# Two-layer conditioned transformer trunk with grouped-query attention, pooling mixer, gated FFNs

A Trainium2 kernel in Tile, and a series of changes to it. Each change is traced through the code, then its result is given.

The kernel keeps 512 token rows in four resident tiles `x[t]`; layer 0 mixes them by attention over 512 tokens and 256 context rows, layer 1 by windowed pooling, and each layer ends in a gated feed-forward with a three-tap convolution. Each full-precision product in `mm3` is three matmuls on high and low parts made by `split`, where the scalar engine copies the high part and the vector engine subtracts. Sixty-four fixed 2 KiB slots hold large operands and are reused by address: `hT` in 0 to 15, the gated activations in 16 to 59, the conditioning row in 60 and 61, `cvt` in 62 and 63. Weights stream through `raw`, `whi` and `wlo`, short-lived rows share four "row" slots, and eight PSUM banks hold sums. Dependences drawn in the order of the code order every reader and writer of the same bytes.

## The inputs

The reference program's inputs, by name, type and shape:

~~~text
x: float32 [1, 512, 1024]
c: float32 [1, 1024]
ctx: float32 [1, 256, 1024]
c_ctx: float32 [1024]
w_mod: float32 [2, 1024, 6144]
b_mod: float32 [2, 6144]
g_pre_mix: float32 [2, 1024]
g_post_mix: float32 [2, 1024]
g_pre_ffn: float32 [2, 1024]
g_post_ffn: float32 [2, 1024]
w_qkv: float32 [1, 1024, 1536]
g_q: float32 [1, 128]
g_k: float32 [1, 128]
w_o: float32 [1, 1024, 1024]
w_pool: float32 [1, 4, 256, 256]
b_pool: float32 [1, 4, 256]
pool_scale: float32 [1, 1024]
w_up: float32 [2, 1024, 5632]
conv_w: float32 [2, 3, 2816]
conv_b: float32 [2, 2816]
w_down: float32 [2, 2816, 1024]
~~~

## The kernel

This version passes the check below.

~~~python
import math
from contextlib import ExitStack
import numpy as np
import concourse.bass as bass
import concourse.tile as tile
from concourse import mybir
from concourse._compat import with_exitstack
from concourse.masks import make_identity
F32 = mybir.dt.float32
F32R = mybir.dt.float32r
AF = mybir.ActivationFunctionType
ALU = mybir.AluOpType
AX = mybir.AxisListType
P = 128
D = 1024
SEQ = 512
CTX = 256
KT = D // P
TT = SEQ // P
CT = CTX // P
H = 8
KV = 2
GRP = H // KV
HD = 128
NK = SEQ + CTX
NKT = NK // P
DFF = 2816
FT = DFF // P
GRID_W = 64
THETA = 10000.0
EPS = 1e-6
SCALE = 1.0 / math.sqrt(HD)
WINDOWS = (2, 4, 8, 16)
HALO = 8
BW = 3 * P + 2 * HALO
NSLOT = 64
@with_exitstack
def trunk(ctx: ExitStack, tc: tile.TileContext, a, out: bass.AP):
    nc = tc.nc
    V, S, G, T = nc.vector, nc.scalar, nc.gpsimd, nc.tensor
    const = ctx.enter_context(tc.tile_pool(name="const", bufs=1))
    wp = ctx.enter_context(tc.tile_pool(name="wp", bufs=5))
    work = ctx.enter_context(tc.tile_pool(name="work", bufs=4))
    small = ctx.enter_context(tc.tile_pool(name="small", bufs=4))
    dram = ctx.enter_context(tc.tile_pool(name="dram", bufs=2, space=bass.MemoryType.DRAM))
    def psum_pool(name):
        return tc.tile_pool(name=name, bufs=1, space=bass.MemoryType.PSUM, reuse_waits="tile")
    banks = ExitStack()
    psum = banks.enter_context(psum_pool("psum0"))
    bank_ = [psum.tile([P, 512], F32, name=f"b{i}") for i in range(8)]
    def bank(i):
        return bank_[i]
    base = nc.bump_sbuf(NSLOT * 2048)[0]
    def place(name, i, shape, dt=F32R):
        return nc.alloc_sbuf_tensor_at(name, [P, *shape], dt, offset=base + int(i * 2048)).ap()
    def slots(name, i, n, dt=F32R):
        return place(name, i, (n, 512), dt)
    def flat(z):
        return z.rearrange("p a b -> p (a b)")
    def rows(name, i, n=2, dt=F32):
        return flat(slots(name, i, n, dt))
    def F(z):
        return z.bitcast(F32)
    ident = const.tile([P, P], F32, name="ident")
    make_identity(nc, ident)
    mhalf = const.tile([P, 8], F32, name="mhalf")
    G.memset(mhalf, -0.5)
    ones = const.tile([33, P], F32R, name="ones")
    one32 = slots("one32", 16, 1, F32)[:33, 0, :P]
    V.memset(one32, 1.0)
    V.tensor_copy(ones, one32)
    gcols = const.tile([P, 4, 2, KT], F32, name="gcols")
    bmod = const.tile([P, 2, 6, KT], F32, name="bmod")
    convc = const.tile([P, 2, FT, 4], F32, name="convc")
    mods = const.tile([P, 2, 6, KT], F32, name="mods")
    cmods = const.tile([P, 2, KT], F32, name="cmods")
    Acol = const.tile([P, 2, 2, KT], F32, name="Acol")
    Acx = const.tile([P, KT], F32, name="Acx")
    Gcol = const.tile([P, 2, 2, KT], F32, name="Gcol")
    scrow = rows("scrow", 60)
    Grow = const.tile([P, D], F32, name="Grow")
    cvt = slots("cvt", 62, 2, F32)
    h32 = const.tile([P, KT, P], F32, name="h32")
    x = [const.tile([P, D], F32, name=f"x{t}") for t in range(TT)]
    def mm3(ps, lhs, rhs, first, last):
        (lh, ll), (rh, rl) = lhs, rhs
        T.matmul(ps, lh, rh, start=first, stop=False)
        T.matmul(ps, lh, rl, start=False, stop=False)
        T.matmul(ps, ll, rh, start=False, stop=last)
    def split(hi, lo, src):
        S.copy(hi, src)
        V.tensor_sub(lo, src, F(hi))
    def load_raw(src):
        raw = wp.tile([P, 1024], F32, tag="raw", name="raw", bufs=2)
        nc.sync.dma_start(out=raw, in_=src)
        return raw
    def load_w(src, n, dst=None):
        raw = load_raw(src)
        if dst is None:
            hi = wp.tile([P, 1024], F32R, tag="whi", name="whi")
            lo = wp.tile([P, 1024], F32R, tag="wlo", name="wlo")
        else:
            hi, lo = dst
        split(hi, lo, raw)
        return tuple(z.rearrange("p (a b) -> p a b", a=n) for z in (hi, lo))
    def row_tile(name):
        return work.tile([P, D], F32, tag="row", name=name)
    def power(v, n):
        r = small.tile([P, 4], F32, tag="rr", name="rr")
        G.tensor_tensor(r[:, :n], v, mhalf[:, :n], op=ALU.pow)
        return r[:, :n]
    def rstd(ss, n, dim):
        v = small.tile([P, 4], F32, tag="rv", name="rv")
        V.tensor_scalar(v[:, :n], ss, 1.0 / dim, EPS, op0=ALU.mult, op1=ALU.add)
        return power(v[:, :n], n)
    HALVES = (slice(0, 512), slice(512, D))
    def rstd_halves(halves, junk):
        ss = small.tile([P, 2], F32, tag="ss2", name="ss2")
        v = small.tile([P, 2], F32, tag="rv2", name="rv2")
        for c in range(2):
            S.activation(junk[:, HALVES[c]], halves[c], AF.Square, accum_out=ss[:, c:c + 1])
        V.tensor_scalar(v[:, 0:1], ss[:, 0:1], 1.0 / D, EPS, op0=ALU.mult, op1=ALU.add)
        V.tensor_scalar(v[:, 1:2], ss[:, 1:2], 1.0 / D, v[:, 0:1], op0=ALU.mult, op1=ALU.add)
        return power(v[:, 1:2], 1)
    def rstd_row(src, junk):
        ss = small.tile([P, 1], F32, tag="ss", name="ss")
        S.activation(junk, src, AF.Square, accum_out=ss)
        return rstd(ss, 1, D)
    mjunk = rows("mjunk", 50)
    mraw = [None]
    def mod_chunk(i, v, j):
        raw = row_tile("mraw") if mraw[0] is None else mraw[0]
        nc.sync.dma_start(out=raw, in_=a["w_mod"][i, v, j])
        bias = bmod[:, i, v, j:j + 1]
        V.tensor_tensor_reduce(raw, raw, scrow, 1.0, bias, ALU.mult, ALU.add, mods[:, i, v, j:j + 1])
    def mod_vector(i, v, then=None):
        def last():
            mod_chunk(i, v, KT - 1)
            if then is not None:
                then()
        return [lambda j=j: mod_chunk(i, v, j) for j in range(KT - 1)] + [last]
    def gain_col(i, n):
        V.scalar_tensor_tensor(Acol[:, i, n, :], mods[:, i, 3 * n + 1, :], 1.0, gcols[:, n, i, :],
                               op0=ALU.add, op1=ALU.mult)
    def gate_col(i, n):
        V.tensor_mul(Gcol[:, i, n, :], mods[:, i, 3 * n + 2, :], gcols[:, 2 + n, i, :])
    def to_row(dst, col):
        d = dram.tile([KT, P], F32, tag="bounce", name="bounce")
        nc.sync.dma_start(out=d.rearrange("j p -> p j"), in_=col)
        nc.sync.dma_start(out=dst, in_=d.rearrange("j p -> (j p)").unsqueeze(0).broadcast_to([P, D]))
    bg = []
    def background(n):
        for _ in range(min(n, len(bg))):
            bg.pop(0)()
    hT = slots("hT", 0, 2 * KT)
    def h_ops(sl):
        return [(hT[:, k, sl], hT[:, KT + k, sl]) for k in range(KT)]
    def halves(z):
        return [z[:, c] for c in HALVES]
    def pre_norm(t, pair, xn, A, Bc):
        r = rstd_halves(halves(x[t]), xn)
        ps = [z.rearrange("p (j s) -> p j s", s=P) for z in pair]
        sl = slice(t * P, (t + 1) * P)
        for c in range(2):
            V.tensor_scalar(xn[:, HALVES[c]], x[t][:, HALVES[c]], r, None, op0=ALU.mult)
            for j in range(4):
                f = 4 * c + j
                T.transpose(ps[c][:, j, :], xn[:, f * P:(f + 1) * P], ident)
        for c in range(2):
            for j in range(4):
                f = 4 * c + j
                if c == 0:
                    V.tensor_scalar(h32[:, f, :], ps[c][:, j, :], A[:, f:f + 1], Bc[:, f:f + 1],
                                    op0=ALU.mult, op1=ALU.add)
                else:
                    S.activation(h32[:, f, :], ps[c][:, j, :], AF.Identity, bias=Bc[:, f:f + 1], scale=A[:, f:f + 1])
        for c in range(2):
            k = slice(4 * c, 4 * c + 4)
            split(hT[:, k, sl], hT[:, KT + 4 * c:KT + 4 * c + 4, sl], h32[:, k, :])
    def post_norm(y, junk, Gt, t):
        r = rstd_halves(y, junk)
        for c in range(2):
            V.scalar_tensor_tensor(y[c], y[c], r, Gt[:, HALVES[c]], op0=ALU.mult, op1=ALU.mult)
            V.tensor_add(x[t][:, HALVES[c]], x[t][:, HALVES[c]], y[c])
    def out_proj(tiles, order, lhs, src, nk, done, each, last=4):
        nb = nk // 2
        def block(t, c, kk, w):
            for k2 in range(2):
                k = 2 * kk + k2
                mm3(B2[t][c], lhs(k, t), (w[0][:, k2, :], w[1][:, k2, :]), k == 0, k == nk - 1)
        tail = []
        for c in range(2):
            for kk in range(nb):
                w = load_w(src(c, kk), 2)
                if c == 1 and kk >= nb - last:
                    tail.append((kk, w))
                else:
                    for t in (order if c == 0 and kk == 0 else tiles):
                        block(t, c, kk, w)
                each(c, kk)
        for t in tiles:
            for kk, w in tail:
                block(t, 1, kk, w)
            done(t)
    crow = row_tile("crow")
    nc.sync.dma_start(out=crow, in_=a["c"][0].broadcast_to([P, D]))
    S.activation(scrow, crow, AF.Silu)
    nc.sync.dma_start(out=bmod, in_=a["b_mod"])
    nc.sync.dma_start(out=gcols, in_=a["gcols"])
    cscrow = rows("cscrow", 48)
    mraws = [rows(f"mraw{n}", 54 + 2 * n) for n in range(3)]
    first = [(v, j) for j in range(KT) for v in range(2)]
    def first_load():
        n = len(KT * [0]) * 2 - len(first)
        v, j = first.pop(0)
        raw = mraws[n % 3]
        nc.sync.dma_start(out=raw, in_=a["w_mod"][0, v, j])
        bias = bmod[:, 0, v, j:j + 1]
        V.tensor_tensor_reduce(mjunk, raw, cscrow, 1.0, bias, ALU.mult, ALU.add, cmods[:, v, j:j + 1])
        V.tensor_tensor_reduce(raw, raw, scrow, 1.0, bias, ALU.mult, ALU.add, mods[:, 0, v, j:j + 1])
    ccrow = row_tile("ccrow")
    nc.sync.dma_start(out=ccrow, in_=a["c"][1].broadcast_to([P, D]))
    S.activation(cscrow, ccrow, AF.Silu)
    first_load()
    xnT = []
    for n in range(CT + TT):
        xn = rows(f"xn{n}", 16 + 2 * n)
        if n < CT:
            src = row_tile("cx")
            nc.sync.dma_start(out=src, in_=a["ctx"][n * P:(n + 1) * P, :])
        else:
            src = x[n - CT]
            nc.sync.dma_start(out=src, in_=a["x"][(n - CT) * P:(n - CT + 1) * P, :])
        r = rstd_row(src, xn)
        S.activation(xn, src, AF.Copy, scale=r)
        xnT.append(xn)
        if n % 2 == 1:
            first_load()
    cTs = [(slots(f"cT{n}", 44 + 2 * n, 2), slots(f"c32{n}", 52 + n, 1, F32)[:, 0, :CTX]) for n in range(2)]
    hh32 = h32.rearrange("p (n a) b -> p n (a b)", n=2)
    wkv = []
    for j in range(KT):
        while first and first[0][1] <= j:
            first_load()
        js = slice(j, j + 1)
        V.scalar_tensor_tensor(Acol[:, 0, 0, js], mods[:, 0, 1, js], 1.0, gcols[:, 0, 0, js], op0=ALU.add, op1=ALU.mult)
        V.scalar_tensor_tensor(Acx[:, js], cmods[:, 1, js], 1.0, gcols[:, 0, 0, js], op0=ALU.add, op1=ALU.mult)
        if j % 2 == 0:
            i = 28 + 2 * j
            wkv.append(load_w(a["w_qkv"][2, j // 2], 2, (rows(f"wkvh{j}", i, dt=F32R), rows(f"wkvl{j}", i + 2, dt=F32R))))
        f = slice(j * P, (j + 1) * P)
        for n in range(CT + TT):
            tp = bank(7)[:, n * P:(n + 1) * P] if n < CT else bank(6)[:, (n - CT) * P:(n - CT + 1) * P]
            T.transpose(tp, xnT[n][:, f], ident)
        cT, c32 = cTs[j % 2]
        h1 = hh32[:, j % 2, :]
        S.activation(h1, bank(6), AF.Identity, bias=mods[:, 0, 0, js], scale=Acol[:, 0, 0, js])
        S.activation(c32, bank(7)[:, :CTX], AF.Identity, bias=cmods[:, 0, js], scale=Acx[:, js])
        split(hT[:, j, :], hT[:, KT + j, :], h1)
        split(cT[:, 0, :CTX], cT[:, 1, :CTX], c32)
        w = (wkv[j // 2][0][:, j % 2, :], wkv[j // 2][1][:, j % 2, :])
        for n in range(CT + TT):
            if n < CT:
                lhs = [cT[:, z, n * P:(n + 1) * P] for z in range(2)]
            else:
                lhs = h_ops(slice((n - CT) * P, (n - CT + 1) * P))[j]
            mm3(bank(n), lhs, w, j == 0, j == KT - 1)
    rope = slots("rope", 44, 2, F32).rearrange("p c (t d) -> p c t d", d=HD)
    gqk = row_tile("gqk")
    ropeg = [slots(f"ropeg{n}", 56 + 2 * n, 2, F32).rearrange("p c (t d) -> p c t d", d=HD) for n in range(2)]
    def fold_rope():
        nc.sync.dma_start(out=rope, in_=a["rope"])
        nc.sync.dma_start(out=gqk[:, :HD], in_=a["g_q"].broadcast_to([P, HD]))
        nc.sync.dma_start(out=gqk[:, HD:2 * HD], in_=a["g_k"].broadcast_to([P, HD]))
        nc.sync.dma_start(out=convc, in_=a["conv"])
        for n in (1, 0):
            gv = gqk[:, n * HD:(n + 1) * HD]
            V.tensor_mul(ropeg[n][:, 0], rope[:, 0], gv.unsqueeze(1).broadcast_to([P, TT, HD]))
            for ax in range(2):
                for hf in range(2):
                    d0, d1 = ax * 64 + hf * 32, ax * 64 + (1 - hf) * 32
                    V.tensor_mul(ropeg[n][:, 1, :, d0:d0 + 32], rope[:, 1, :, d0:d0 + 32],
                                 gv[:, d1:d1 + 32].unsqueeze(1).broadcast_to([P, TT, 32]))
    def rotate(src, n, t, nh, t1, t2):
        cos, sin = ropeg[n][:, 0, t], ropeg[n][:, 1, t]
        V.tensor_mul(t1.rearrange("p (h d) -> p h d", d=HD), src.rearrange("p (h d) -> p h d", d=HD),
                     cos.unsqueeze(1).broadcast_to([P, nh, HD]))
        s4 = src.rearrange("p (y f d) -> p y f d", f=2, d=32)
        o4 = t2.rearrange("p (y f d) -> p y f d", f=2, d=32)
        r4 = sin.rearrange("p (x f d) -> p x f d", f=2, d=32)
        for hf in range(2):
            V.tensor_mul(o4[:, :, hf, :].rearrange("p (h x) d -> p h x d", x=2),
                         s4[:, :, 1 - hf, :].rearrange("p (h x) d -> p h x d", x=2),
                         r4[:, :, hf, :].unsqueeze(1).broadcast_to([P, nh, 2, 32]))
        V.tensor_add(t1, t1, t2)
    kvg = [place(f"kv{g}", 16 + 6 * g, (4, NK)) for g in range(KV)]
    kT = [[kvg[g][:, z, :] for z in range(2)] for g in range(KV)]
    vT = [[kvg[g][:, 2 + z, :].rearrange("p (n d) -> p n d", d=HD) for z in range(2)] for g in range(KV)]
    def do_kv(n):
        ps = bank(n)
        k = ps[:, :KV * HD]
        ssk = small.tile([P, 4], F32, tag="ssk", name="ssk")
        row = row_tile("kn")
        t1, t2, kn = (row[:, i * 256:(i + 1) * 256] for i in range(3))
        for h in range(KV):
            S.activation(kn[:, h * HD:(h + 1) * HD], k[:, h * HD:(h + 1) * HD], AF.Square, accum_out=ssk[:, h:h + 1])
        r = rstd(ssk[:, :KV], KV, HD)
        vi = TT + n if n < CT else n - CT
        for g in range(KV):
            split(vT[g][0][:, vi, :], vT[g][1][:, vi, :], ps[:, (KV + g) * HD:(KV + g + 1) * HD])
        if n < CT:
            for h in range(KV):
                V.scalar_tensor_tensor(kn[:, h * HD:(h + 1) * HD], k[:, h * HD:(h + 1) * HD], r[:, h:h + 1],
                                       gqk[:, HD:2 * HD], op0=ALU.mult, op1=ALU.mult)
        else:
            rotate(k, 1, n - CT, KV, t1, t2)
            for h in range(KV):
                S.activation(kn[:, h * HD:(h + 1) * HD], t1[:, h * HD:(h + 1) * HD], AF.Copy, scale=r[:, h:h + 1])
        for g in range(KV):
            T.transpose(ps[:, g * P:(g + 1) * P], kn[:, g * HD:(g + 1) * HD], ident)
        for g in range(KV):
            split(kT[g][0][:, vi * P:(vi + 1) * P], kT[g][1][:, vi * P:(vi + 1) * P], ps[:, g * P:(g + 1) * P])
    qT = [[slots(f"qT{c}{z}", 28 + 8 * c + 4 * z, 4) for z in range(2)] for c in range(KV)]
    pT = [[place(f"pT{n}{z}", 44 + 6 * n + 3 * z, (NKT, 256)) for z in range(2)] for n in range(2)]
    def q_mm(c, t, ps, ws, ks):
        for k in ks:
            hi, lo = ws[k // 2]
            mm3(ps, h_ops(slice(t * P, (t + 1) * P))[k], (hi[:, k % 2, :], lo[:, k % 2, :]), k == 0, k == KT - 1)
    def q_done(c, t, ps):
        ssq = small.tile([P, 4], F32, tag="ssq", name="ssq")
        row = row_tile("qr")
        t1, t2 = row[:, :512], row[:, 512:]
        for h in range(4):
            S.activation(t2[:, h * HD:(h + 1) * HD], ps[:, h * HD:(h + 1) * HD], AF.Square, accum_out=ssq[:, h:h + 1])
        r = rstd(ssq, 4, HD)
        rs = small.tile([P, 4], F32, tag="rs", name="rs")
        V.tensor_scalar(rs, r, SCALE, None, op0=ALU.mult)
        rotate(ps, 0, t, 4, t1, t2)
        for h in range(4):
            S.activation(t1[:, h * HD:(h + 1) * HD], t1[:, h * HD:(h + 1) * HD], AF.Copy, scale=rs[:, h:h + 1])
        for h in range(4):
            T.transpose(ps[:, h * P:(h + 1) * P], t1[:, h * HD:(h + 1) * HD], ident)
        hi, lo = (z[:, :, t * P:(t + 1) * P] for z in qT[c])
        split(hi, lo, ps.rearrange("p (h s) -> p h s", h=4))
    fold_rope()
    wq = [load_w(a["w_qkv"][0, kk], 2) for kk in range(4)]
    qbank = [6, 7, 6, 7]
    for t in range(TT):
        q_mm(0, t, bank(qbank[t]), wq, range(KT))
        if t == 0:
            for n in range(CT + TT):
                do_kv(n)
        q_done(0, t, bank(qbank[t]))
    mraw[0] = rows("mraw", 62)
    bg += mod_vector(0, 2, lambda: (gate_col(0, 0), to_row(Grow, Gcol[:, 0, 0, :])))
    bg += mod_vector(0, 3) + mod_vector(0, 4, lambda: gain_col(0, 1))
    banks.close()
    psum = banks.enter_context(psum_pool("psum1"))
    sc_ps = [psum.tile([P, 1024], F32, name=f"sc{i}") for i in range(2)]
    tp_ps = [psum.tile([P, 512], F32, name=f"tp{i}") for i in range(2)]
    inner = ExitStack()
    psum = inner.enter_context(psum_pool("psum1q"))
    q1_ps = [psum.tile([P, 512], F32, name=f"q1{i}") for i in range(2)]
    heads = [(g, t, hh) for g in range(KV) for t in range(TT) for hh in range(GRP)]
    p_of = {}
    tp_n = [0]
    def tp_next():
        tp_n[0] += 1
        return tp_ps[tp_n[0] % 2]
    def scores(i):
        g, t, hh = heads[i]
        ps = sc_ps[i % 2]
        ql = tuple(z[:, hh, t * P:(t + 1) * P] for z in qT[g])
        for sl in (slice(0, SEQ), slice(SEQ, NK)):
            mm3(ps[:, sl], ql, [z[:, sl] for z in kT[g]], True, True)
        nm = small.tile([P, 1], F32, tag="nm", name="nm")
        V.tensor_reduce(nm, ps[:, :NK], axis=AX.X, op=ALU.max, negate=True)
        p = row_tile("p")[:, :NK]
        sm = small.tile([P, 1], F32, tag="sm", name="sm")
        S.activation(p, ps[:, :NK], AF.Exp, bias=nm, accum_out=sm)
        ri = small.tile([P, 1], F32, tag="ri", name="ri")
        V.reciprocal(ri, sm)
        S.activation(p, p, AF.Copy, scale=ri)
        p_of[i] = p
    def values(i):
        g, t, hh = heads[i]
        p = p_of.pop(i)
        pt = pT[hh // 2]
        for n in range(2):
            tp = tp_next()[:, :3 * P]
            for kt in range(3):
                T.transpose(tp[:, kt * P:(kt + 1) * P], p[:, (3 * n + kt) * P:(3 * n + kt + 1) * P], ident)
            hi, lo = (z[:, 3 * n:3 * n + 3, (hh % 2) * P:(hh % 2 + 1) * P] for z in pt)
            split(hi, lo, tp.rearrange("p (k s) -> p k s", k=3))
        if hh % 2 == 0:
            return
        po = tp_next()[:, :256]
        for kt in range(NKT):
            mm3(po, [z[:, kt, :] for z in vT[g]], [z[:, kt, :] for z in pt], kt == 0, kt == NKT - 1)
        hi, lo = (z[:, hh - 1:hh + 1, t * P:(t + 1) * P] for z in qT[g])
        split(hi, lo, po.rearrange("p (h s) -> p h s", h=2))
    wo_dst = [None] * 5 + [(rows("wo5h", 56, dt=F32R), rows("wo5l", 58, dt=F32R)),
                           (rows("wo6h", 16, dt=F32R), rows("wo6l", 18, dt=F32R)),
                           (rows("wo7h", 20, dt=F32R), rows("wo7l", 62, dt=F32R))]
    wo, fill = [], []
    def wo_block(t, n, y_ps):
        c, kk = n // 4, n % 4
        hi, lo = wo[n]
        for k2 in range(2):
            k = 2 * kk + k2
            lhs = [z[:, k % 4, t * P:(t + 1) * P] for z in qT[k // 4]]
            mm3(y_ps[c], lhs, (hi[:, k2, :], lo[:, k2, :]), k == 0, k == KT - 1)
        if n == 7:
            row = row_tile("mixrow")
            post_norm(y_ps, row, Grow, t)
            pre_norm(t, y_ps, row, Acol[:, 0, 1], mods[:, 0, 3])
    DEPTH = 2
    for i in range(len(heads) + DEPTH):
        if i == len(heads) // 2 + DEPTH:
            inner.close()
            psum = inner.enter_context(psum_pool("psum1y"))
            y_ps = [psum.tile([P, 512], F32, name=f"y{c}") for c in range(2)]
        if i < len(heads):
            scores(i)
            g, t, hh = heads[i]
            if g == 0:
                if i == 0:
                    wq = [load_w(a["w_qkv"][1, kk], 2) for kk in range(4)]
                q_mm(1, t, q1_ps[t % 2], wq, range(2 * hh, 2 * hh + 2))
                if hh == GRP - 1:
                    q_done(1, t, q1_ps[t % 2])
                background(1 + i % 2)
            elif len(wo) < 8:
                for _ in range(2):
                    n = len(wo)
                    wo.append(load_w(a["w_o"][n // 4, n % 4], 2, wo_dst[n]))
        for _ in range(min(2, len(fill))):
            fill.pop(0)(y_ps)
        if i >= DEPTH:
            values(i - DEPTH)
            g, t, hh = heads[i - DEPTH]
            if g == 1 and hh == GRP - 1:
                fill += [lambda y, t=t, n=n: wo_block(t, n, y) for n in range(8)]
    inner.close()
    banks.close()
    psum = banks.enter_context(psum_pool("psum2"))
    B2 = [[psum.tile([P, 512], F32, name=f"b{i}{c}") for c in range(2)] for i in range(4)]
    for f in fill:
        f(B2[2])
    def up(i, aT, per_pair, early=2):
        def mm(ps, w, sl):
            hs = h_ops(sl)
            for n in range(2):
                for k in range(KT):
                    mm3(ps[n][:, sl], (w[n][0][:, k, :], w[n][1][:, k, :]), hs[k], k == 0, k == KT - 1)
        def act(f):
            ps = B2[f % 4]
            gate, val = ps
            cc = convc[:, i, f, :]
            cv = cvt[:, f % 2, :]
            S.activation(cv, gate, AF.Identity, bias=cc[:, 3:4], scale=cc[:, 1:2])
            V.scalar_tensor_tensor(cv[:, 1:], gate[:, :SEQ - 1], cc[:, 0:1], cv[:, 1:], op0=ALU.mult, op1=ALU.add)
            V.scalar_tensor_tensor(cv[:, :SEQ - 1], gate[:, 1:], cc[:, 2:3], cv[:, :SEQ - 1],
                                   op0=ALU.mult, op1=ALU.add)
            S.activation(cv, cv, AF.Silu)
            V.tensor_mul(cv, val, cv)
            split(aT[f][:, 0, :], aT[f][:, 1, :], cv)
        load = lambda f: [load_w(a["w_up"][i, f, n], KT) for n in range(2)]
        ws = [load(f) for f in range(early)]
        for half in range(2):
            for f in range(early):
                mm(B2[f], ws[f], slice(half * 256, (half + 1) * 256))
                if half:
                    act(f)
        for f in range(early, FT):
            mm(B2[f % 4], load(f), slice(0, SEQ))
            act(f)
            per_pair(f)
    a0 = [slots(f"a0_{f}", 16 + 2 * f, 2) for f in range(FT)]
    mraw[0] = None
    bg += mod_vector(0, 5, lambda: (gate_col(0, 1), to_row(Grow, Gcol[:, 0, 1, :])))
    bg += mod_vector(1, 0) + mod_vector(1, 1, lambda: gain_col(1, 0))
    bg += mod_vector(1, 2, lambda: gate_col(1, 0))
    bg += mod_vector(1, 3) + mod_vector(1, 4, lambda: gain_col(1, 1))
    bg += mod_vector(1, 5, lambda: gate_col(1, 1))
    up(0, a0, lambda f: background(3))
    Gm1 = flat(cvt)
    hTp = [[slots(f"hTp{n}{z}", 32 + 4 * n + 2 * z, 2) for z in range(2)] for n in range(2)]
    wpl_dst = [[rows(f"wpl{n}{z}", i + 2 * z, dt=F32R) for z in range(2)] for n, i in enumerate((16, 20))]
    Arow, Brow = rows("Arow", 24), rows("Brow", 26)
    bandt = rows("band", 28, 4)[:, :4 * BW].rearrange("p (g b) -> p g b", g=4)
    bp = rows("bp", 60, dt=F32R)
    wpl, hx = [], []
    def pool_bias():
        ps, b = row_tile("psr"), row_tile("bpr")
        nc.sync.dma_start(out=ps, in_=a["pool_scale"].broadcast_to([P, D]))
        V.memset(b[0:33, :], 0.0)
        nc.sync.dma_start(out=b[0:1, :], in_=a["b_pool"])
        nc.sync.dma_start(out=b[32:33, :], in_=a["b_pool"])
        V.tensor_mul(b[0:33, :], b[0:33, :], ps[0:33, :])
        S.copy(bp[0:33, :], b[0:33, :])
        V.tensor_sub(bp[32:33, :], b[32:33, :], F(bp[32:33, :]))
        return ps
    def pool_weights(ps):
        for kk in range(2):
            raw = load_raw(a["w_pool"][kk])
            V.tensor_mul(raw, raw, ps)
            hi, lo = wpl_dst[kk]
            split(hi, lo, raw)
            wpl.append(tuple(z.rearrange("p (g e) -> p g e", g=4) for z in (hi, lo)))
    def mix(t):
        ps = [z.rearrange("p (j s) -> p j s", s=P) for z in B2[t]]
        var = 0 if t == 0 else 2 if t == TT - 1 else 1
        hi, lo = (z.rearrange("p a (j s) -> p (a j) s", s=P) for z in hTp[t % 2])
        for c in range(2):
            for i in range(4):
                j = 4 * c + i
                g = j // 2
                f = slice(j * P, (j + 1) * P)
                parts = [(hx[t], slice(var * P, (var + 1) * P), slice(0, P))]
                if t > 0:
                    parts.append((hx[t - 1], slice(3 * P, 3 * P + HALO), slice(0, HALO)))
                if t < TT - 1 and g > 0:
                    parts.append((hx[t + 1], slice(3 * P + HALO, BW), slice(P - HALO, P)))
                for n, (h, bs, os) in enumerate(parts):
                    T.matmul(ps[c][:, i, os], h[:, f], bandt[:, g, bs], start=n == 0, stop=n == len(parts) - 1)
            k = slice(4 * c, 4 * c + 4)
            split(hi[:, k, :], lo[:, k, :], ps[c])
        for g in range(4):
            y = B2[t][g // 2][:, (g % 2) * 256:(g % 2 + 1) * 256]
            for k in range(2):
                j = 2 * g + k
                mm3(y, (hi[:, j, :], lo[:, j, :]), (wpl[k][0][:, g, :], wpl[k][1][:, g, :]), k == 0, False)
            T.matmul(y, ones, bp[0:33, g * 256:(g + 1) * 256], start=False, stop=True)
        row = row_tile("mixrow")
        post_norm(B2[t], row, Gm1, t)
        pre_norm(t, B2[t], row, Acol[:, 1, 1], mods[:, 1, 3])
    hx_at = (40, 42)
    def after_ffn0(t):
        h = rows(f"hx{t}", hx_at[t]) if t < 2 else row_tile("hx")
        post_norm(B2[t], h, Grow, t)
        r = rstd_halves(halves(x[t]), h)
        for c in HALVES:
            V.scalar_tensor_tensor(h[:, c], x[t][:, c], r, Arow[:, c], op0=ALU.mult, op1=ALU.mult)
            V.tensor_add(h[:, c], h[:, c], Brow[:, c])
        hx.append(h)
        if t > 0:
            mix(t - 1)
        if t == TT - 1:
            mix(t)
    ps_row = []
    def each0(c, kk):
        background(1)
        if c == 0 and kk == 8:
            background(100)
        if c == 0 and kk == 10:
            to_row(Gm1, Gcol[:, 1, 0, :])
            ps_row.append(pool_bias())
        if c == 1 and kk == 4:
            pool_weights(ps_row[0])
            to_row(Arow, Acol[:, 1, 0, :])
            to_row(Brow, mods[:, 1, 0, :])
            nc.sync.dma_start(out=bandt, in_=a["band"])
    def down(i, aT, done, each):
        out_proj(range(TT), (2, 3, 0, 1), lambda k, t: [aT[k][:, z, t * P:(t + 1) * P] for z in range(2)],
                 lambda c, kk: a["w_down"][i, c, kk], FT, done, each)
    down(0, a0, after_ffn0, each0)
    a1 = [slots(f"a1_{f}", 16 + 2 * f, 2) for f in range(FT)]
    up(1, a1, lambda f: None)
    to_row(Grow, Gcol[:, 1, 1, :])
    def finish(t):
        row = row_tile("outrow")
        post_norm(B2[t], row, Grow, t)
        nc.sync.dma_start(out=out[t * P:(t + 1) * P, :], in_=x[t])
    down(1, a1, finish, lambda c, kk: None)
    banks.close()
def _constants():
    f = np.float32
    rows = SEQ // GRID_W
    pairs = HD // 4
    r = np.repeat(np.arange(rows, dtype=f), GRID_W)
    c = np.tile(np.arange(GRID_W, dtype=f), rows)
    iv = (f(THETA) ** (-np.arange(pairs, dtype=f) / f(pairs))).astype(f)
    ang = np.stack([r[:, None] * iv, c[:, None] * iv], axis=1).astype(f)
    cos, sin = np.cos(ang), np.sin(ang)
    C = np.stack([cos, cos], axis=2).reshape(TT, P, HD)
    Sn = np.stack([-sin, sin], axis=2).reshape(TT, P, HD)
    rope = np.ascontiguousarray(np.stack([C, Sn]).transpose(2, 0, 1, 3)).astype(f)
    t = np.arange(SEQ)
    band = np.zeros((P, 4, BW), f)
    for g, w in enumerate(WINDOWS):
        lo, hi = np.clip(t - w // 2, 0, SEQ), np.clip(t + (w - w // 2), 0, SEQ)
        m = ((t[:, None] >= lo) & (t[:, None] < hi)).astype(f) * (f(1.0) / (hi - lo).astype(f))
        e = m - np.eye(SEQ, dtype=f)
        for v, k in enumerate((0, 1, TT - 1)):
            band[:, g, v * P:(v + 1) * P] = e[k * P:(k + 1) * P, k * P:(k + 1) * P]
        band[:, g, 3 * P:3 * P + HALO] = e[0:P, P:P + HALO]
        band[:, g, 3 * P + HALO:] = e[2 * P:3 * P, 2 * P - HALO:2 * P]
    return rope, band
def _layout(x, c, ctx, c_ctx, w_mod, b_mod, g_pre_mix, g_post_mix, g_pre_ffn, g_post_ffn,
            w_qkv, g_q, g_k, w_o, w_pool, b_pool, pool_scale, w_up, conv_w, conv_b, w_down):
    n = np.ascontiguousarray
    col = lambda v: v.reshape(*v.shape[:-1], KT, P)
    rope, band = _constants()
    m = {
        "x": x.reshape(SEQ, D),
        "ctx": ctx.reshape(CTX, D),
        "c": np.stack([c.reshape(1, D), c_ctx.reshape(1, D)]),
        "gcols": col(np.stack([g_pre_mix, g_pre_ffn, g_post_mix, g_post_ffn])).transpose(3, 0, 1, 2),
        "w_mod": w_mod.reshape(2, D, 6, KT, P).transpose(0, 2, 3, 4, 1),
        "b_mod": b_mod.reshape(2, 6, KT, P).transpose(3, 0, 1, 2),
        "g_q": g_q.reshape(1, HD),
        "g_k": g_k.reshape(1, HD),
        "w_qkv": w_qkv.reshape(4, 2, P, 3, 512).transpose(3, 0, 2, 1, 4).reshape(3, 4, P, 1024),
        "w_o": w_o.reshape(4, 2, P, 2, 512).transpose(3, 0, 2, 1, 4).reshape(2, 4, P, 1024),
        "w_pool": w_pool.reshape(4, 2, P, 256).transpose(1, 2, 0, 3).reshape(2, P, 1024),
        "b_pool": b_pool.reshape(1, D),
        "pool_scale": pool_scale.reshape(1, D),
        "w_up": w_up.reshape(2, KT, P, 2, FT, P).transpose(0, 4, 3, 2, 1, 5).reshape(2, FT, 2, P, KT * P),
        "conv": np.concatenate([conv_w, conv_b[:, None, :]], axis=1).reshape(2, 4, FT, P).transpose(3, 0, 2, 1),
        "w_down": w_down.reshape(2, FT // 2, 2, P, 2, 512).transpose(0, 4, 1, 3, 2, 5).reshape(2, 2, FT // 2, P, 1024),
        "rope": rope,
        "band": band,
    }
    return {k: n(v) for k, v in m.items()}
def kernel(**inputs):
    import concourse.bacc as bacc
    from concourse.bass_utils import run_bass_kernel_spmd
    nc = bacc.Bacc("TRN2", target_bir_lowering=False, num_devices=1, dynamic_dma_scratch_size=1024)
    arrays, aps = {}, {}
    for name, v in _layout(**{k: np.asarray(v) for k, v in inputs.items()}).items():
        arrays[f"in_{name}"] = v
        aps[name] = nc.dram_tensor(f"in_{name}", v.shape, mybir.dt.from_np(v.dtype), kind="ExternalInput").ap()
    out = nc.dram_tensor("out_x", (SEQ, D), F32, kind="ExternalOutput").ap()
    with tile.TileContext(nc) as tc:
        trunk(tc, aps, out)
    r = run_bass_kernel_spmd(nc, [arrays], core_ids=[0])
    return r.results[0]["out_x"].reshape(1, SEQ, D)
~~~

## The check

Each version is built for the chip and then run in the instruction-level simulator with its race detector on. The run must end, and the outputs must be finite and agree with the reference within bounds. A version can fail by a data race (a PSUM bank conflict among them), a semaphore race, a deadlock, NaN or inf, wrong values, a read of memory that it has not written, or a refusal by the build. The simulator fills memory that was never written with NaN and refuses most reads of bytes that still belong to an earlier tile. Tile gives a tile its slot at its first write; tiles of one tag take their slots in the order in which the code first writes them, while other ready work may be reordered; a deadlock over slots is found when the kernel is built.

## Change 1, to the kernel above

~~~diff
--- before.py
+++ after.py
@@ -177,12 +177,14 @@
         for c in range(2):
             k = slice(4 * c, 4 * c + 4)
             split(hT[:, k, sl], hT[:, KT + 4 * c:KT + 4 * c + 4, sl], h32[:, k, :])
-    def post_norm(y, junk, Gt, t):
-        r = rstd_halves(y, junk)
-        for c in range(2):
-            V.scalar_tensor_tensor(y[c], y[c], r, Gt[:, HALVES[c]], op0=ALU.mult, op1=ALU.mult)
-            V.tensor_add(x[t][:, HALVES[c]], x[t][:, HALVES[c]], y[c])
-    def out_proj(tiles, order, lhs, src, nk, done, each, last=4):
+    def post_norm(y, row, Gt, t):
+        r = rstd_halves(y, row)
+        for c in range(2):
+            V.tensor_mul(row[:, HALVES[c]], y[c], Gt[:, HALVES[c]])
+        for c in range(2):
+            xc = x[t][:, HALVES[c]]
+            V.scalar_tensor_tensor(xc, row[:, HALVES[c]], r, xc, op0=ALU.mult, op1=ALU.add)
+    def out_proj(tiles, order, lhs, src, nk, done, each, last=4, dst=()):
         nb = nk // 2
         def block(t, c, kk, w):
             for k2 in range(2):
@@ -191,8 +193,9 @@
         tail = []
         for c in range(2):
             for kk in range(nb):
-                w = load_w(src(c, kk), 2)
-                if c == 1 and kk >= nb - last:
+                n = kk - (nb - last) if c else -1
+                w = load_w(src(c, kk), 2, dst[n] if 0 <= n < len(dst) else None)
+                if n >= 0:
                     tail.append((kk, w))
                 else:
                     for t in (order if c == 0 and kk == 0 else tiles):
@@ -464,7 +467,8 @@
                                    op0=ALU.mult, op1=ALU.add)
             S.activation(cv, cv, AF.Silu)
             V.tensor_mul(cv, val, cv)
-            split(aT[f][:, 0, :], aT[f][:, 1, :], cv)
+            for half in range(2):
+                split(aT[half][f][:, 0, :], aT[half][f][:, 1, :], cv[:, half * 256:(half + 1) * 256])
         load = lambda f: [load_w(a["w_up"][i, f, n], KT) for n in range(2)]
         ws = [load(f) for f in range(early)]
         for half in range(2):
@@ -476,7 +480,12 @@
             mm(B2[f % 4], load(f), slice(0, SEQ))
             act(f)
             per_pair(f)
-    a0 = [slots(f"a0_{f}", 16 + 2 * f, 2) for f in range(FT)]
+    LAST = 8
+    EARLY = FT - 2 * LAST
+    def gated(name):
+        at = lambda h, f: 16 + (2 * f + h if f < EARLY else 2 * EARLY + 2 * LAST * h + f - EARLY)
+        return [[place(f"{name}_{h}_{f}", at(h, f), (2, 256)) for f in range(FT)] for h in range(2)]
+    a0 = gated("a0")
     mraw[0] = None
     bg += mod_vector(0, 5, lambda: (gate_col(0, 1), to_row(Grow, Gcol[:, 0, 1, :])))
     bg += mod_vector(1, 0) + mod_vector(1, 1, lambda: gain_col(1, 0))
@@ -485,12 +494,13 @@
     bg += mod_vector(1, 5, lambda: gate_col(1, 1))
     up(0, a0, lambda f: background(3))
     Gm1 = flat(cvt)
-    hTp = [[slots(f"hTp{n}{z}", 32 + 4 * n + 2 * z, 2) for z in range(2)] for n in range(2)]
     wpl_dst = [[rows(f"wpl{n}{z}", i + 2 * z, dt=F32R) for z in range(2)] for n, i in enumerate((16, 20))]
     Arow, Brow = rows("Arow", 24), rows("Brow", 26)
     bandt = rows("band", 28, 4)[:, :4 * BW].rearrange("p (g b) -> p g b", g=4)
+    hTp = [[slots(f"hTp{n}{z}", 32 + 4 * n + 2 * z, 2) for z in range(2)] for n in range(2)]
+    wtail = [tuple(rows(f"wtail{n}{z}", 4 * n + 2 * z, dt=F32R) for z in range(2)) for n in range(4)]
     bp = rows("bp", 60, dt=F32R)
-    wpl, hx = [], []
+    wpl, hx, mixrow = [], [], []
     def pool_bias():
         ps, b = row_tile("psr"), row_tile("bpr")
         nc.sync.dma_start(out=ps, in_=a["pool_scale"].broadcast_to([P, D]))
@@ -534,20 +544,27 @@
             T.matmul(y, ones, bp[0:33, g * 256:(g + 1) * 256], start=False, stop=True)
         row = row_tile("mixrow")
         post_norm(B2[t], row, Gm1, t)
-        pre_norm(t, B2[t], row, Acol[:, 1, 1], mods[:, 1, 3])
-    hx_at = (40, 42)
+        mixrow.append(row)
+    def mixed(t):
+        pre_norm(t, B2[t], mixrow[t], Acol[:, 1, 1], mods[:, 1, 3])
     def after_ffn0(t):
-        h = rows(f"hx{t}", hx_at[t]) if t < 2 else row_tile("hx")
+        if t == 1:
+            nc.sync.dma_start(out=bandt, in_=a["band"])
+        h = row_tile("hx") if t < 2 else rows(f"hx{t}", 36 + 2 * t)
         post_norm(B2[t], h, Grow, t)
         r = rstd_halves(halves(x[t]), h)
         for c in HALVES:
-            V.scalar_tensor_tensor(h[:, c], x[t][:, c], r, Arow[:, c], op0=ALU.mult, op1=ALU.mult)
-            V.tensor_add(h[:, c], h[:, c], Brow[:, c])
+            V.tensor_mul(h[:, c], x[t][:, c], Arow[:, c])
+        for c in HALVES:
+            V.scalar_tensor_tensor(h[:, c], h[:, c], r, Brow[:, c], op0=ALU.mult, op1=ALU.add)
         hx.append(h)
         if t > 0:
             mix(t - 1)
         if t == TT - 1:
-            mix(t)
+            for n in range(TT):
+                if n == 2:
+                    mix(t)
+                mixed(n)
     ps_row = []
     def each0(c, kk):
         background(1)
@@ -556,23 +573,23 @@
         if c == 0 and kk == 10:
             to_row(Gm1, Gcol[:, 1, 0, :])
             ps_row.append(pool_bias())
-        if c == 1 and kk == 4:
-            pool_weights(ps_row[0])
+        if c == 1 and kk == FT // 2 - LAST:
             to_row(Arow, Acol[:, 1, 0, :])
             to_row(Brow, mods[:, 1, 0, :])
-            nc.sync.dma_start(out=bandt, in_=a["band"])
-    def down(i, aT, done, each):
-        out_proj(range(TT), (2, 3, 0, 1), lambda k, t: [aT[k][:, z, t * P:(t + 1) * P] for z in range(2)],
-                 lambda c, kk: a["w_down"][i, c, kk], FT, done, each)
-    down(0, a0, after_ffn0, each0)
-    a1 = [slots(f"a1_{f}", 16 + 2 * f, 2) for f in range(FT)]
+            pool_weights(ps_row[0])
+    def down(i, aT, done, each, last, dst=()):
+        def lhs(k, t):
+            return [aT[t // 2][k][:, z, t % 2 * P:(t % 2 + 1) * P] for z in range(2)]
+        out_proj(range(TT), (2, 3, 0, 1), lhs, lambda c, kk: a["w_down"][i, c, kk], FT, done, each, last, dst)
+    down(0, a0, after_ffn0, each0, LAST, wtail)
+    a1 = gated("a1")
     up(1, a1, lambda f: None)
     to_row(Grow, Gcol[:, 1, 1, :])
     def finish(t):
         row = row_tile("outrow")
         post_norm(B2[t], row, Grow, t)
         nc.sync.dma_start(out=out[t * P:(t + 1) * P, :], in_=x[t])
-    down(1, a1, finish, lambda c, kk: None)
+    down(1, a1, finish, lambda c, kk: None, 4)
     banks.close()
 def _constants():
     f = np.float32
~~~

The change rewrites `post_norm`, splits a0 and a1 by token half with `gated`, lengthens the first `out_proj` tail to eight weight pairs, four in `wtail`, and defers `pre_norm` into `mixed`. Two things are to be checked: whether `wtail`, `bandt`, `hTp`, `hx` and `hT` are each written only after the last read of the bytes they replace, and whether the four "row" slots cover `hx` and `mixrow` without deadlock.

`gated` gives each `a0` tile one slot: f 0 to 5 take 16 to 27; f 6 to 21 take 28 to 43 for half 0 and 44 to 59 for half 1. With c = 1, kk 0 to 2 read f 0 to 5 at once, and `each0` then fills `wpl_dst`, `Arow` and `Brow` in 16 to 27. `wtail` enters slots 0 to 15 after `up(0, a0, lambda f: background(3))` has read `hT`.

Tiles 0 and 1 read half 0 alone, so slots 28 to 43 are spent when `after_ffn0` reaches `if t == 1:`. `bandt` (28 to 31), `hTp` (32 to 39) and the fixed `hx` (40 to 43) follow. `mixed` writes `hT` at t = 3, behind the last tail block and its `wtail` reads.

The "row" tiles come as `hx[0]`, `hx[1]`, then `mixrow` 0 to 3. The first four fill the slots. `hx[0]` is last read in tile 1's `mix`, before `mixrow[2]` is written; `hx[1]` by tile 2's pooling matmuls, before `mixrow[3]`. Each wait is for earlier code, so no circle closes.

Verdict: it passes the check.

Result: the version passed the check.

## Change 2, on top of change 1

~~~diff
--- before.py
+++ after.py
@@ -577,6 +577,7 @@
             to_row(Arow, Acol[:, 1, 0, :])
             to_row(Brow, mods[:, 1, 0, :])
             pool_weights(ps_row[0])
+            nc.sync.dma_start(out=bandt, in_=a["band"])
     def down(i, aT, done, each, last, dst=()):
         def lhs(k, t):
             return [aT[t // 2][k][:, z, t % 2 * P:(t % 2 + 1) * P] for z in range(2)]
~~~

The change adds a second load of `a["band"]` into `bandt`, issued in `each0` right after `pool_weights`, and keeps the load in `after_ffn0`. Two things are to be checked: whether every `a0` tile in slots 28 to 31 has had its last read by the tail blocks of `out_proj` when the added load is issued, and whether `bandt` holds the band when `mix` first reads it.

`bandt` starts at slot 28 and fills 1600 words, so its bytes are those of half 0 of f 6 to 8 and the first 256 bytes of f 9. The added load is issued in `each0` under `if c == 1 and kk == FT // 2 - LAST:`, at kk = 3. By then the c = 1 pass has multiplied kk 0 to 2 only, that is f 0 to 5. From kk 3 on, `tail.append((kk, w))` puts the blocks off until all weights are loaded.

The tail loop opens with t = 0, kk = 3, k = 6, and `lhs` returns `aT[0][6]` in slot 28. The load precedes this read in the code, so `a0_0_6` is read from bytes that belong to `bandt`, and the read is refused. On a chip, band coefficients would enter the down projection in place of gated activations.

The load in `after_ffn0` is issued at t = 1, behind tile 1's tail, and `mix(t - 1)` first reads `bandt` later in that call. The band is in place there; the fault is met before, at tile 0's first tail matmul.

Verdict: it reads memory that it has not written, or goes out of bounds.

Result: the version read memory that it had not written, or went out of bounds.

~~~text
RuntimeError: Attempt to read data for sbuf tensor a0_0_6_2713 (id: 365) accessed memory that's potentially conflicting with
  - band_4547 (line 55, id: 597)
~~~

## Change 3, to the kernel above

~~~diff
--- before.py
+++ after.py
@@ -351,7 +351,6 @@
             for n in range(CT + TT):
                 do_kv(n)
         q_done(0, t, bank(qbank[t]))
-    mraw[0] = rows("mraw", 62)
     bg += mod_vector(0, 2, lambda: (gate_col(0, 0), to_row(Grow, Gcol[:, 0, 0, :])))
     bg += mod_vector(0, 3) + mod_vector(0, 4, lambda: gain_col(0, 1))
     banks.close()
~~~

The change removes the assignment of `mraw[0]` to slot 62, so `mod_chunk` takes a "row" tile during the attention loop as well. Two things are to be checked: whether the four "row" slots serve `mraw`, `qr` and the `p` tiles held across `DEPTH` heads without deadlock, and whether every later reader of slots 62 and 63, through `wo7l` or `cvt`, reads bytes written for it.

`mod_chunk` needs its "row" slot for one DMA and one `V.tensor_tensor_reduce`. Iteration i of the attention loop, for i below 16, first writes `p` of head i, then `qr` if `hh == GRP - 1`, then one or two `mraw` tiles from `background(1 + i % 2)`; `values(i - DEPTH)` comes last. Until then heads i - 2, i - 1 and i hold three slots. The fourth is handed on: `qr` ends with the transposes of `q_done`, each `mraw` with its reduce, and the next tile is first written after that. Before head i + 1 is written, the slot of head i - 2 is free as well. Every wait looks back in the code, so no circle forms. The 24 chunks (8 + 16) are used up by i = 15, before any `mixrow`.

Slots 62 and 63 next hold `wo7l`, which `split` in `load_w` writes whole at i = 19, two weight pairs per iteration from 16. `wo_block` reads it at n = 7, lastly through `f(B2[2])`. Afterwards `up` writes each `cv` whole with `AF.Identity` before the in-place additions read it. Each reader finds its own bytes.

Verdict: it passes the check.

Result: the version passed the check.

## Change 4, to the kernel above

~~~diff
--- before.py
+++ after.py
@@ -535,7 +535,7 @@
         row = row_tile("mixrow")
         post_norm(B2[t], row, Gm1, t)
         pre_norm(t, B2[t], row, Acol[:, 1, 1], mods[:, 1, 3])
-    hx_at = (40, 42)
+    hx_at = (36, 38)
     def after_ffn0(t):
         h = rows(f"hx{t}", hx_at[t]) if t < 2 else row_tile("hx")
         post_norm(B2[t], h, Grow, t)
~~~

The change moves the fixed places of `hx[0]` and `hx[1]` from slots 40 and 42 to slots 36 and 38. Two things are to be checked: whether the `a0` tiles in slots 36 to 39 have had their last read before `after_ffn0` writes there, and whether `hx[0]` and `hx[1]` stay intact through their last reads in `mix`, given where `hTp` is written.

`a0` tile f starts at slot 16 + 2f, so slots 36 to 39 hold f 10 and 11, the operands of kk 5. In the c = 1 pass only kk 7 to 10 go to `tail`, since `nb - last` is 7. Therefore kk 5 is multiplied for all four tiles before the first `done(t)`, and `after_ffn0` writes on spent bytes.

`hTp` entry n, z starts at 32 + 4n + 2z. `hTp10` is 36 and 37 and `hTp11` is 38 and 39: exactly the new places of `hx[0]` and `hx[1]`. At t = 2 `after_ffn0` calls `mix` for tile 1, which picks `hTp[t % 2]`. Its two calls of `split(hi[:, k, :], lo[:, k, :], ps[c])` cover slots 36 to 39 entirely, `lo` over `hx[1]`.

At t = 3 `mix` for tile 2 appends `hx[t - 1]`, which is `hx[1]`, to `parts`, and its matmul reads `h[:, f]` from slots 38 and 39. Those bytes belong to `hTp11`, so the read is refused. On a chip, low parts of pooled rows would stand in for tile 1's normalised tokens in tile 2's halo.

Verdict: it reads memory that it has not written, or goes out of bounds.

Result: the version read memory that it had not written, or went out of bounds.

~~~text
RuntimeError: Attempt to read data for sbuf tensor hx1_5153 (id: 658) accessed memory that's potentially conflicting with
  - hTp11_4478 (line 55, id: 572)
~~~

## Change 5, on top of change 1

~~~diff
--- before.py
+++ after.py
@@ -561,10 +561,7 @@
         if t > 0:
             mix(t - 1)
         if t == TT - 1:
-            for n in range(TT):
-                if n == 2:
-                    mix(t)
-                mixed(n)
+            mix(t)
     ps_row = []
     def each0(c, kk):
         background(1)
~~~

The change replaces the closing loop of `after_ffn0`, which calls `mix(t)` once and `mixed(n)` for each tile, with a single call of `mix(t)`. Two things are to be checked: whether `hT` holds the normalised rows of all four tiles when `up(1, ...)` reads it, and whether the "row" slots held by `mixrow` are released in time for the later "row" tiles.

The four `wtail` pairs start at slots 4n + 2z and cover slots 0 to 15, the whole of `hT`. `load_w` writes them at c = 1, kk 3 to 6 of the first down projection, and all four tiles read them in the tail. In the version it starts from, `mixed(n)` then calls `pre_norm`, whose `split` refills `hT` for each tile. Here `mix` ends at `mixrow.append(row)`, so the last writes to slots 0 to 15 before `up(1, a1, lambda f: None)` are those of `wtail`.

The first `mm` of that `up` covers tokens 0 to 255, and entry k = 0 of `h_ops` is `hT[:, 0, sl]` in slot 0. Those bytes belong to `wtail00`, so the read of `hT` is refused. On a chip, the second feed-forward would multiply down-projection weights in place of normalised rows.

Each `mixrow` tile is last read by the `V.scalar_tensor_tensor` of its own `post_norm`, which frees its slot within that `mix`. `hx[0]`, `hx[1]` and one `mixrow` need three of four slots, so `outrow` is served.

Verdict: it reads memory that it has not written, or goes out of bounds.

Result: the version read memory that it had not written, or went out of bounds.

~~~text
RuntimeError: Attempt to read data for sbuf tensor hT_108 (id: 27) accessed memory that's potentially conflicting with
  - wtail00_4552 (line 55, id: 602)
~~~

## Change 6, on top of change 3

~~~diff
--- before.py
+++ after.py
@@ -127,11 +127,11 @@
         S.activation(junk, src, AF.Square, accum_out=ss)
         return rstd(ss, 1, D)
     mjunk = rows("mjunk", 50)
-    mraw = [None]
-    def mod_chunk(i, v, j):
-        raw = row_tile("mraw") if mraw[0] is None else mraw[0]
-        nc.sync.dma_start(out=raw, in_=a["w_mod"][i, v, j])
+    def mod_chunk(i, v, j, ctxrow=None):
+        raw = load_raw(a["w_mod"][i, v, j])
         bias = bmod[:, i, v, j:j + 1]
+        if ctxrow is not None:
+            V.tensor_tensor_reduce(mjunk, raw, ctxrow, 1.0, bias, ALU.mult, ALU.add, cmods[:, v, j:j + 1])
         V.tensor_tensor_reduce(raw, raw, scrow, 1.0, bias, ALU.mult, ALU.add, mods[:, i, v, j:j + 1])
     def mod_vector(i, v, then=None):
         def last():
@@ -446,7 +446,7 @@
     B2 = [[psum.tile([P, 512], F32, name=f"b{i}{c}") for c in range(2)] for i in range(4)]
     for f in fill:
         f(B2[2])
-    def up(i, aT, per_pair, early=2):
+    def up(i, put, per_pair, early=2):
         def mm(ps, w, sl):
             hs = h_ops(sl)
             for n in range(2):
@@ -463,7 +463,7 @@
                                    op0=ALU.mult, op1=ALU.add)
             S.activation(cv, cv, AF.Silu)
             V.tensor_mul(cv, val, cv)
-            split(aT[f][:, 0, :], aT[f][:, 1, :], cv)
+            put(f, cv)
         load = lambda f: [load_w(a["w_up"][i, f, n], KT) for n in range(2)]
         ws = [load(f) for f in range(early)]
         for half in range(2):
@@ -475,19 +475,28 @@
             mm(B2[f % 4], load(f), slice(0, SEQ))
             act(f)
             per_pair(f)
-    a0 = [slots(f"a0_{f}", 16 + 2 * f, 2) for f in range(FT)]
-    mraw[0] = None
+    a0 = [place(f"a0_{n}", i, (m, FT, 2, P)) for n, (i, m) in enumerate(((16, 1), (27, 2), (49, 1)))]
+    a0_of = ((0, 0), (1, 0), (1, 1), (2, 0))
+    def put0(f, cv):
+        o = 0
+        for z in a0:
+            m = z.shape[1]
+            split(z[:, :, f, 0, :], z[:, :, f, 1, :], cv[:, o:o + m * P].rearrange("p (m s) -> p m s", m=m))
+            o += m * P
+    def lhs0(k, t):
+        n, m = a0_of[t]
+        return a0[n][:, m, k, 0, :], a0[n][:, m, k, 1, :]
     bg += mod_vector(0, 5, lambda: (gate_col(0, 1), to_row(Grow, Gcol[:, 0, 1, :])))
     bg += mod_vector(1, 0) + mod_vector(1, 1, lambda: gain_col(1, 0))
     bg += mod_vector(1, 2, lambda: gate_col(1, 0))
     bg += mod_vector(1, 3) + mod_vector(1, 4, lambda: gain_col(1, 1))
     bg += mod_vector(1, 5, lambda: gate_col(1, 1))
-    up(0, a0, lambda f: background(3))
+    up(0, put0, lambda f: background(2))
     Gm1 = flat(cvt)
-    hTp = [[slots(f"hTp{n}{z}", 32 + 4 * n + 2 * z, 2) for z in range(2)] for n in range(2)]
-    wpl_dst = [[rows(f"wpl{n}{z}", i + 2 * z, dt=F32R) for z in range(2)] for n, i in enumerate((16, 20))]
-    Arow, Brow = rows("Arow", 24), rows("Brow", 26)
-    bandt = rows("band", 28, 4)[:, :4 * BW].rearrange("p (g b) -> p g b", g=4)
+    hTp = [[slots(f"hTp{n}{z}", 28 + 4 * n + 2 * z, 2) for z in range(2)] for n in range(2)]
+    wpl_dst = [[rows(f"wpl{n}{z}", i + 2 * z, dt=F32R) for z in range(2)] for n, i in enumerate((41, 45))]
+    Arow, Brow = rows("Arow", 23), rows("Brow", 25)
+    bandt = rows("band", 19, 4)[:, :4 * BW].rearrange("p (g b) -> p g b", g=4)
     bp = rows("bp", 60, dt=F32R)
     wpl, hx = [], []
     def pool_bias():
@@ -534,7 +543,7 @@
         row = row_tile("mixrow")
         post_norm(B2[t], row, Gm1, t)
         pre_norm(t, B2[t], row, Acol[:, 1, 1], mods[:, 1, 3])
-    hx_at = (40, 42)
+    hx_at = (36, 38)
     def after_ffn0(t):
         h = rows(f"hx{t}", hx_at[t]) if t < 2 else row_tile("hx")
         post_norm(B2[t], h, Grow, t)
@@ -550,28 +559,35 @@
     ps_row = []
     def each0(c, kk):
         background(1)
-        if c == 0 and kk == 8:
+        if c == 1 and kk == 0:
             background(100)
-        if c == 0 and kk == 10:
             to_row(Gm1, Gcol[:, 1, 0, :])
             ps_row.append(pool_bias())
-        if c == 1 and kk == 4:
-            pool_weights(ps_row[0])
+    def done0(t):
+        if t == 0:
             to_row(Arow, Acol[:, 1, 0, :])
             to_row(Brow, mods[:, 1, 0, :])
             nc.sync.dma_start(out=bandt, in_=a["band"])
-    def down(i, aT, done, each):
-        out_proj(range(TT), (2, 3, 0, 1), lambda k, t: [aT[k][:, z, t * P:(t + 1) * P] for z in range(2)],
-                 lambda c, kk: a["w_down"][i, c, kk], FT, done, each)
-    down(0, a0, after_ffn0, each0)
+        if t == 2:
+            pool_weights(ps_row[0])
+        todo.append(t)
+    todo = []
+    def each1(c, kk):
+        n = 11 * c + kk
+        if n in (0, 4, 8):
+            after_ffn0(todo.pop(0))
+    w_down0 = lambda c, kk: a["w_down"][0, c, kk]
+    out_proj((0, 1, 2), (2, 0, 1), lhs0, w_down0, FT, done0, each0)
+    out_proj((3,), (3,), lhs0, w_down0, FT, after_ffn0, each1, last=0)
     a1 = [slots(f"a1_{f}", 16 + 2 * f, 2) for f in range(FT)]
-    up(1, a1, lambda f: None)
+    up(1, lambda f, cv: split(a1[f][:, 0, :], a1[f][:, 1, :], cv), lambda f: None)
     to_row(Grow, Gcol[:, 1, 1, :])
     def finish(t):
         row = row_tile("outrow")
         post_norm(B2[t], row, Grow, t)
         nc.sync.dma_start(out=out[t * P:(t + 1) * P, :], in_=x[t])
-    down(1, a1, finish, lambda c, kk: None)
+    out_proj(range(TT), (2, 3, 0, 1), lambda k, t: [a1[k][:, z, t * P:(t + 1) * P] for z in range(2)],
+             lambda c, kk: a["w_down"][1, c, kk], FT, finish, lambda c, kk: None)
     banks.close()
 def _constants():
     f = np.float32
~~~

The change sends modulation loads through `load_raw`, stores `a0` per token tile, and runs the first down projection in two `out_proj` passes, the second for tile 3 with `after_ffn0` interleaved. Two things are to be checked: whether `Arow`, `Brow`, `bandt`, `wpl_dst`, `hTp` and `hx` overwrite only `a0` bytes already read for the last time, and whether the interleaved work leaves tile 3's accumulation in `B2[3]` undisturbed.

Each token tile of `a0` takes 11 slots: 16 to 26, 27 to 37, 38 to 48 and 49 to 59. In the first `out_proj` the tail finishes tile t just before `done0(t)`. At t = 0 that writes `bandt` (19 to 22), `Arow` (23, 24) and `Brow` (25, 26), all on tile 0. At t = 2 `pool_weights` writes 41 to 48, on tile 2. `hTp` (28 to 35), `hx[0]` and `hx[1]` (36 to 39) are written in the second pass, where `lhs0` reads 49 to 59 alone. These ranges are also disjoint from one another.

`each1` calls `after_ffn0` for t = 0, 1 and 2 at n = 0, 4 and 8; those calls use `B2[0]`, `B2[1]` and `B2[2]`. Tile 3 sums k 0 to 21 in `B2[3][0]`, then in `B2[3][1]`. Each is 2048 bytes, one bank, and the Trainium skill's page "PSUM — Partial Sum Buffer" states that a starting matmul clears written bits in its own bank only. The interleaved starts leave tile 3's sums alone, and `done(t)` reads `B2[3]` after both halves.

Verdict: it passes the check.

Result: the version passed the check.

## Change 7, on top of change 6

~~~diff
--- before.py
+++ after.py
@@ -543,7 +543,7 @@
         row = row_tile("mixrow")
         post_norm(B2[t], row, Gm1, t)
         pre_norm(t, B2[t], row, Acol[:, 1, 1], mods[:, 1, 3])
-    hx_at = (36, 38)
+    hx_at = (40, 42)
     def after_ffn0(t):
         h = rows(f"hx{t}", hx_at[t]) if t < 2 else row_tile("hx")
         post_norm(B2[t], h, Grow, t)
~~~

The change moves the fixed places of `hx[0]` and `hx[1]` from slots 36 and 38 to slots 40 and 42. Two things are to be checked: whether the weights that `pool_weights` splits into `wpl_dst` are intact at every read in `mix`, and whether the `a0` bytes in slots 40 to 43 have had their last read before `after_ffn0` writes there.

`wpl_dst` starts at slots 41 and 45: `wpl00` is 41 and 42, `wpl01` is 43 and 44. `pool_weights` splits into them in `done0` at t = 2, at the end of the first `out_proj`. The second `out_proj` then calls `after_ffn0` from `each1`. For t = 0 it writes `hx0`, now slots 40 and 41, and for t = 1 `hx1`, slots 42 and 43. So slot 41, the first half of `wpl00`, becomes columns 512 to 1023 of `hx0`; `hx1` takes the rest of `wpl00` and half of `wpl01`.

`mix` for tile 0 runs inside `after_ffn0` at t = 1, after both writes. Its first `mm3` takes `wpl[k][0][:, g, :]` with k = 0 and g = 0, the first 1024 bytes of slot 41. This read of `wpl00` meets bytes that belong to `hx0` and is refused. On a chip, normalised rows would be multiplied as weights.

The `a0` bytes in 40 to 43 are token tile 2's (38 to 48). They are last read in the first pass, before its tail, and the second pass reads 49 to 59, so that place holds.

Verdict: it reads memory that it has not written, or goes out of bounds.

Result: the version read memory that it had not written, or went out of bounds.

~~~text
RuntimeError: Attempt to read data for sbuf tensor wpl00_4521 (id: 561) accessed memory that's potentially conflicting with
  - hx0_5148 (line 55, id: 658)
~~~
